# PEER tail: new overlay of the second-phase SBUF buffers, earlier loads of value group 1, and a re-spread schedule of the sample-row dots

A Trainium2 kernel in raw Bass, reviewed for correctness before it was run.

## The reference

~~~python
import math
import jax, jax.numpy as jnp
from jax import lax
import numpy as np
D_MODEL = 1024
BATCH = 1
SEQ = 512
DEPTH = 1
DEC_BATCH = 8
DEC_SEQ = 8
PAST_LEN = 4096
PAGE_SIZE = 128
MIX_WIDTH = D_MODEL
ML_WIDTH = MIX_WIDTH // 2
ML_HEADS = 4
ML_HD = ML_WIDTH // ML_HEADS
ML_CHUNK = 64
CONV_W = 4
RW_WIDTH = MIX_WIDTH - ML_WIDTH
RW_HD = 64
RW_HEADS = RW_WIDTH // RW_HD
DECAY_LORA = 64
AAA_LORA = 64
GATE_LORA = 128
PEER_HEADS = 8
N_KEYS = 128
N_EXPERTS = N_KEYS * N_KEYS
PEER_QDIM = 256
PEER_TOPK = 16
PEER_BLOCK = 128
NORM_EPS = 1e-6
ML_NORM_EPS = 1e-6
GN_EPS = RW_HD * 1e-5
M_INIT = -1e30
ML_COLS = 4 * ML_WIDTH + 2 * ML_HEADS
RW_COLS = 3 * RW_WIDTH + DECAY_LORA + AAA_LORA + GATE_LORA
IN_COLS = ML_COLS + RW_COLS
kernel_name = 'hymba_mlstm_rwkv7_peer_step'
def rmsnorm(x, g):
    xf = x.astype(jnp.float32)
    y = xf * lax.rsqrt(jnp.mean(xf * xf, axis=-1, keepdims=True) + NORM_EPS)
    return (y * g.astype(jnp.float32)).astype(x.dtype)
def head_norm(y, g, eps):
    mu = jnp.mean(y, axis=-1, keepdims=True)
    var = jnp.mean(jnp.square(y - mu), axis=-1, keepdims=True)
    y = (y - mu) * lax.rsqrt(var + eps)
    return y.reshape(y.shape[:2] + (-1,)) * g
def mlstm_chunkwise(q, k, v, ig, lf, C0, n0, m0):
    B, H, T, DH = q.shape
    L = math.gcd(T, ML_CHUNK)
    nc = T // L
    to_chunks = lambda a: jnp.moveaxis(a.reshape((B, H, nc, L) + a.shape[3:]), 2, 0)
    causal = jnp.tril(jnp.ones((L, L), dtype=bool))
    def chunk_step(carry, inp):
        C, n, m = carry
        qc, kc, vc, ic, fc = inp
        b = jnp.cumsum(fc, axis=-1)
        log_d = jnp.where(causal, b[..., :, None] - b[..., None, :] + ic[..., None, :], -jnp.inf)
        log_inter = b + m[..., None]
        m_t = jnp.maximum(log_inter, jnp.max(log_d, axis=-1))
        d = jnp.exp(log_d - m_t[..., None])
        s_inter = jnp.exp(log_inter - m_t)
        qk = jnp.einsum('bhtd,bhsd->bhts', qc, kc) * d
        num = s_inter[..., None] * jnp.einsum('bhtd,bhde->bhte', qc, C) + jnp.einsum('bhts,bhse->bhte', qk, vc)
        den = s_inter * jnp.einsum('bhtd,bhd->bht', qc, n) + jnp.sum(qk, axis=-1)
        h = num / jnp.maximum(jnp.abs(den), jnp.exp(-m_t))[..., None]
        m_new = m_t[..., -1]
        s_state = jnp.exp(b[..., -1] + m - m_new)
        w_chunk = jnp.exp(b[..., -1:] - b + ic - m_new[..., None])
        C_new = s_state[..., None, None] * C + jnp.einsum('bhs,bhsd,bhse->bhde', w_chunk, kc, vc)
        n_new = s_state[..., None] * n + jnp.einsum('bhs,bhsd->bhd', w_chunk, kc)
        return (C_new, n_new, m_new), h
    (C1, n1, m1), hs = lax.scan(chunk_step, (C0, n0, m0), tuple(to_chunks(a) for a in (q, k, v, ig, lf)))
    h = jnp.moveaxis(hs, 0, 2).reshape(B, H, T, DH)
    return h, C1, n1, m1
def mlstm_mixer(cols, conv0, C0, n0, m0, conv_w, conv_b, b_i, b_f, norm_g):
    B, T, _ = cols.shape
    qk_raw = cols[..., :2 * ML_WIDTH]
    v = cols[..., 2 * ML_WIDTH:3 * ML_WIDTH]
    o = cols[..., 3 * ML_WIDTH:4 * ML_WIDTH]
    ig = cols[..., 4 * ML_WIDTH:4 * ML_WIDTH + ML_HEADS] + b_i
    fg = cols[..., 4 * ML_WIDTH + ML_HEADS:] + b_f
    ext = jnp.concatenate([conv0, qk_raw], axis=1)
    qk = conv_b + sum(ext[:, j:j + T] * conv_w[j] for j in range(CONV_W))
    qk = jax.nn.silu(qk)
    heads = lambda a: a.reshape(B, T, ML_HEADS, ML_HD).transpose(0, 2, 1, 3)
    q = heads(qk[..., :ML_WIDTH])
    k = heads(qk[..., ML_WIDTH:]) * (ML_HD ** -0.5)
    h, C1, n1, m1 = mlstm_chunkwise(q, k, heads(v), ig.transpose(0, 2, 1),
                                    jax.nn.log_sigmoid(fg).transpose(0, 2, 1), C0, n0, m0)
    h = head_norm(h.transpose(0, 2, 1, 3), norm_g, ML_NORM_EPS) * jax.nn.sigmoid(o)
    return h, C1, n1, m1, ext[:, T:]
def rwkv7_mixer(cols, shift0, S0, mu, w0, w2, a0, a2, g2, k_k, k_a, r_k, gn_g, gn_b):
    B, T, _ = cols.shape
    W = RW_WIDTH
    prev = jnp.concatenate([shift0[:, None, :], cols[:, :-1]], axis=1)
    xs = cols + (prev - cols) * mu
    r, k, v = xs[..., :W], xs[..., W:2 * W], xs[..., 2 * W:3 * W]
    wd = xs[..., 3 * W:3 * W + DECAY_LORA]
    ad = xs[..., 3 * W + DECAY_LORA:3 * W + DECAY_LORA + AAA_LORA]
    gd = xs[..., 3 * W + DECAY_LORA + AAA_LORA:]
    w_log = -jax.nn.softplus(-(w0 + jnp.tanh(wd) @ w2)) - 0.5
    decay = jnp.exp(-jnp.exp(w_log))
    a = jax.nn.sigmoid(a0 + ad @ a2)
    g = jax.nn.sigmoid(gd) @ g2
    kk = k * k_k
    k = k * (1.0 + (a - 1.0) * k_a)
    heads = lambda t: t.reshape(B, T, RW_HEADS, RW_HD)
    r, k, v, kk, a, decay = map(heads, (r, k, v, kk, a, decay))
    kk = kk / jnp.maximum(jnp.linalg.norm(kk, axis=-1, keepdims=True), 1e-12)
    def step(S, inp):
        rt, wt, kt, vt, kkt, at = inp
        sa = jnp.einsum('bhvk,bhk->bhv', S, -kkt)
        S = S * wt[:, :, None, :] + sa[..., None] * (kkt * at)[:, :, None, :] + vt[..., None] * kt[:, :, None, :]
        return S, jnp.einsum('bhvk,bhk->bhv', S, rt)
    S1, ys = lax.scan(step, S0, tuple(jnp.swapaxes(t, 0, 1) for t in (r, decay, k, v, kk, a)))
    y = head_norm(jnp.swapaxes(ys, 0, 1), gn_g, GN_EPS) + gn_b
    y = y + (jnp.sum(r * k * r_k, axis=-1, keepdims=True) * v).reshape(B, T, W)
    return y * g, S1, cols[:, -1]
def peer(h, w_q, sub_keys, u_emb, v_emb):
    B, T, D = h.shape
    n = B * T
    n_blocks = -(-n // PEER_BLOCK)
    flat = jnp.pad(h.reshape(n, D), ((0, n_blocks * PEER_BLOCK - n), (0, 0))).reshape(n_blocks, PEER_BLOCK, D)
    def block(xb):
        q = (xb @ w_q).astype(jnp.float32).reshape(PEER_BLOCK, PEER_HEADS, 2, PEER_QDIM // 2)
        s = jnp.einsum('bhpd,hpkd->bhpk', q, sub_keys.astype(jnp.float32))
        sv, si = lax.top_k(s, PEER_TOPK)
        cand = (sv[:, :, 0, :, None] + sv[:, :, 1, None, :]).reshape(PEER_BLOCK, PEER_HEADS, PEER_TOPK * PEER_TOPK)
        cv, ci = lax.top_k(cand, PEER_TOPK)
        i1 = jnp.take_along_axis(si[:, :, 0], ci // PEER_TOPK, axis=-1)
        i2 = jnp.take_along_axis(si[:, :, 1], ci % PEER_TOPK, axis=-1)
        idx = i1 * N_KEYS + i2
        gate = jax.nn.softmax(cv, axis=-1)
        act = jax.nn.gelu(jnp.einsum('bhkd,bd->bhk', u_emb[idx], xb).astype(jnp.float32), approximate=False)
        return jnp.einsum('bhk,bhkd->bd', (gate * act).astype(v_emb.dtype), v_emb[idx])
    out = lax.map(block, flat)
    return out.reshape(-1, D)[:n].reshape(B, T, D).astype(h.dtype)
def hybrid_layer(x, C0, n0, m0, conv0, S0, shift0,
                 norm_mix_g, w_in, ml_conv_w, ml_conv_b, ml_b_i, ml_b_f, ml_norm_g,
                 rw_mu, rw_w0, rw_w2, rw_a0, rw_a2, rw_g2, rw_k_k, rw_k_a, rw_r_k, rw_gn_g, rw_gn_b,
                 w_out, norm_ffn_g, peer_w_q, peer_sub_keys, peer_u, peer_v):
    f32 = jnp.float32
    cols = (rmsnorm(x, norm_mix_g) @ w_in).astype(f32)
    ml_out, C1, n1, m1, conv1 = mlstm_mixer(cols[..., :ML_COLS], conv0.astype(f32), C0.astype(f32),
                                            n0.astype(f32), m0.astype(f32), ml_conv_w, ml_conv_b,
                                            ml_b_i, ml_b_f, ml_norm_g)
    rw_out, S1, shift1 = rwkv7_mixer(cols[..., ML_COLS:], shift0.astype(f32), S0.astype(f32), rw_mu,
                                     rw_w0, rw_w2, rw_a0, rw_a2, rw_g2, rw_k_k, rw_k_a, rw_r_k,
                                     rw_gn_g, rw_gn_b)
    mix = jnp.concatenate([ml_out, rw_out], axis=-1).astype(x.dtype)
    x = x + mix @ w_out
    x = x + peer(rmsnorm(x, norm_ffn_g), peer_w_q, peer_sub_keys, peer_u, peer_v)
    return x, (C1, n1, m1, conv1, S1, shift1)
def trunk(x, states, layer_weights, norm_final_g):
    new = [[] for _ in states]
    for l in range(DEPTH):
        lw = [w[l] for w in layer_weights]
        x, st = hybrid_layer(x, *[s[l] for s in states], *lw)
        for lst, s_new, s_old in zip(new, st, states):
            lst.append(s_new.astype(s_old.dtype))
    return rmsnorm(x, norm_final_g), [jnp.stack(lst) for lst in new]
def setup_inputs(seed: int = 0) -> dict:
    key = jax.random.key(seed)
    ks = iter(jax.random.split(key, 40))
    nrm = lambda shape, scale: scale * jax.random.normal(next(ks), shape, jnp.float32)
    unif = lambda shape, lo, hi: jax.random.uniform(next(ks), shape, jnp.float32, lo, hi)
    L = DEPTH
    return {
        'x_prompt': nrm((BATCH, SEQ, D_MODEL), 1.0),
        'x_sample': nrm((DEC_BATCH, DEC_SEQ, D_MODEL), 1.0),
        'state_mlstm_C': nrm((L, DEC_BATCH, ML_HEADS, ML_HD, ML_HD), 0.05),
        'state_mlstm_n': nrm((L, DEC_BATCH, ML_HEADS, ML_HD), 0.5),
        'state_mlstm_m': nrm((L, DEC_BATCH, ML_HEADS), 1.0),
        'state_mlstm_conv': nrm((L, DEC_BATCH, CONV_W - 1, 2 * ML_WIDTH), 1.0),
        'state_rwkv_S': nrm((L, DEC_BATCH, RW_HEADS, RW_HD, RW_HD), 0.3),
        'state_rwkv_shift': nrm((L, DEC_BATCH, RW_COLS), 1.0),
        'norm_mix_g': 1.0 + nrm((L, D_MODEL), 0.02),
        'w_in': nrm((L, D_MODEL, IN_COLS), D_MODEL ** -0.5),
        'ml_conv_w': nrm((L, CONV_W, 2 * ML_WIDTH), 0.5),
        'ml_conv_b': nrm((L, 2 * ML_WIDTH), 0.02),
        'ml_b_i': nrm((L, ML_HEADS), 0.1),
        'ml_b_f': unif((L, ML_HEADS), 3.0, 6.0),
        'ml_norm_g': 1.0 + nrm((L, ML_WIDTH), 0.02),
        'rw_mu': unif((L, RW_COLS), 0.0, 1.0),
        'rw_w0': unif((L, RW_WIDTH), -6.0, 1.0),
        'rw_w2': nrm((L, DECAY_LORA, RW_WIDTH), 0.1),
        'rw_a0': nrm((L, RW_WIDTH), 0.1),
        'rw_a2': nrm((L, AAA_LORA, RW_WIDTH), 0.1),
        'rw_g2': nrm((L, GATE_LORA, RW_WIDTH), GATE_LORA ** -0.5),
        'rw_k_k': 0.85 + nrm((L, RW_WIDTH), 0.02),
        'rw_k_a': 1.0 + nrm((L, RW_WIDTH), 0.02),
        'rw_r_k': nrm((L, RW_HEADS, RW_HD), 0.1),
        'rw_gn_g': 1.0 + nrm((L, RW_WIDTH), 0.02),
        'rw_gn_b': nrm((L, RW_WIDTH), 0.02),
        'w_out': nrm((L, MIX_WIDTH, D_MODEL), MIX_WIDTH ** -0.5),
        'norm_ffn_g': 1.0 + nrm((L, D_MODEL), 0.02),
        'peer_w_q': nrm((L, D_MODEL, PEER_HEADS * PEER_QDIM), D_MODEL ** -0.5),
        'peer_sub_keys': nrm((L, PEER_HEADS, 2, N_KEYS, PEER_QDIM // 2), (PEER_QDIM // 2) ** -0.5),
        'peer_u': nrm((L, N_EXPERTS, D_MODEL), D_MODEL ** -0.5),
        'peer_v': nrm((L, N_EXPERTS, D_MODEL), PEER_HEADS ** -0.5),
        'norm_final_g': 1.0 + nrm((D_MODEL,), 0.02),
    }
def reference(x_prompt, x_sample, state_mlstm_C, state_mlstm_n, state_mlstm_m, state_mlstm_conv,
              state_rwkv_S, state_rwkv_shift,
              norm_mix_g, w_in, ml_conv_w, ml_conv_b, ml_b_i, ml_b_f, ml_norm_g,
              rw_mu, rw_w0, rw_w2, rw_a0, rw_a2, rw_g2, rw_k_k, rw_k_a, rw_r_k, rw_gn_g, rw_gn_b,
              w_out, norm_ffn_g, peer_w_q, peer_sub_keys, peer_u, peer_v, norm_final_g):
    layer_weights = (norm_mix_g, w_in, ml_conv_w, ml_conv_b, ml_b_i, ml_b_f, ml_norm_g,
                     rw_mu, rw_w0, rw_w2, rw_a0, rw_a2, rw_g2, rw_k_k, rw_k_a, rw_r_k, rw_gn_g, rw_gn_b,
                     w_out, norm_ffn_g, peer_w_q, peer_sub_keys, peer_u, peer_v)
    f32 = jnp.float32
    z = lambda *s: jnp.zeros((DEPTH, BATCH) + s, f32)
    prompt_states = (z(ML_HEADS, ML_HD, ML_HD), z(ML_HEADS, ML_HD),
                     jnp.full((DEPTH, BATCH, ML_HEADS), M_INIT, f32), z(CONV_W - 1, 2 * ML_WIDTH),
                     z(RW_HEADS, RW_HD, RW_HD), z(RW_COLS))
    sample_states = (state_mlstm_C, state_mlstm_n, state_mlstm_m, state_mlstm_conv,
                     state_rwkv_S, state_rwkv_shift)
    y_prompt, (p_C, p_n, p_m, p_conv, p_S, p_shift) = trunk(x_prompt, prompt_states, layer_weights, norm_final_g)
    y_sample, (s_C, s_n, s_m, s_conv, s_S, s_shift) = trunk(x_sample, sample_states, layer_weights, norm_final_g)
    return (y_prompt, y_sample, p_C, p_n, p_m, p_conv, p_S, p_shift, s_C, s_n, s_m, s_conv, s_S, s_shift)
_drawn_inputs = setup_inputs
def setup_inputs(seed=0):
    import zlib
    import numpy as np
    out = dict(_drawn_inputs(seed))
    spreads = {}
    factors = {'ml_norm_g': 46.742,
     'rw_k_a': 2.697,
     'rw_gn_g': 44.13,
     'rw_gn_b': 42.78,
     'norm_final_g': 20.362,
     'rw_k_k': 8.036,
     'norm_ffn_g': 19.259,
     'rw_r_k': 3.825}
    for name, (base, spread) in spreads.items():
        noise = np.random.default_rng([zlib.crc32(name.encode()), seed]).standard_normal(out[name].shape)
        drawn = base * np.exp(spread * noise) if base else spread * noise
        out[name] = __import__('jax').numpy.asarray(drawn.astype(out[name].dtype))
    for name, factor in factors.items():
        out[name] = (out[name] * factor).astype(out[name].dtype)
    return out
~~~

## The kernel before

This version passed the check below.

Parts that the change does not touch are left out, as marked.

~~~python
import concourse.bass as bass
from concourse import mybir
from contextlib import ExitStack
import math
D = 1024
SEQ = 512
NB, NS = 8, 8
SAMP = NB * NS
NT = SEQ + SAMP
KD = D // 128
MLH = 4
NE = 128 * 128
PT = SEQ // 128
TILES = [(t * 128, 128) for t in range(PT)] + [(SEQ, SAMP)]
DS = SEQ - 64
FTILES = [(0, 128), (128, 128), (256, 128), (384, 64), (DS, 128)]
MCH = 128
RCH = 64
CW = 4
RT_TILES = 14
EXQ = 3 + SEQ + NB * (NS + 3)
EXR = 1 + SEQ + NB * (NS + 1)
HEADS, TOPK = 8, 16
GE = 4
EG = NE // 128 // GE
GU = 2
UG = NE // 128 // GU
ORDER = [4, 0, 1, 2, 3]
HEAD0 = 12
GROUPS_OF = [0, 16, 16, 13, 4]
TAIL = 3
G0 = [HEAD0 + sum(GROUPS_OF[:t]) for t in range(5)]
GATED_END = G0[4] + GROUPS_OF[4]
assert GATED_END + TAIL == UG
QUADS = [2] * 32 + [4 if j in (2, 6, 12) else 2 for j in range(13)] + [4] * 4
QUAD0 = [sum(QUADS[:j]) for j in range(len(QUADS) + 1)]
assert QUAD0[-1] == DS // 4
HEAD_DOTS, TAIL_DOTS = 8, 5
DOTS = [3 if j % 16 in (8, 14, 15) else 2 for j in range(32)] + [1 if q == 4 else 2 for q in QUADS[32:45]] + [3] * 4
DOT0 = [HEAD_DOTS + sum(DOTS[:j]) for j in range(len(DOTS) + 1)]
assert DOT0[-1] + TAIL_DOTS * TAIL == HEADS * TOPK
SLOTS = HEADS * TOPK
RING = 4
GC = 32
NCH = DS // GC
HN = NT // 2
NEG = -1.0e30
ML_END = 2056
PCOL = {}
_at = 0
for _n, _w in [("g_mix", 8), ("conv_w", 32), ("conv_b", 8), ("ml_g", 4), ("mu", 14), ("w0", 4), ("a0", 4),
               ("k_k", 4), ("k_a", 4), ("r_k", 4), ("gn_g", 4), ("gn_b", 4)]:
    PCOL[_n] = _at
    _at += _w
NPAR = _at
def hybrid_step(nc, xT_d, x_d, par_d, small_d, conv0_d, shift0_d, cn0_d, s0_d, w_in, w2_d, a2_d, g2_d,
                w_out, gffn_d, gfin_d, w_q, sub_d, pu, pu_rows, pv,
                y_o, cn_p_o, m_o, conv_o, s_p_o, shift_o, cn_s_o, s_s_o):
    f32 = mybir.dt.float32
    f32r = mybir.dt.float32r
    u32 = mybir.dt.uint32
    bf16 = mybir.dt.bfloat16
    ALU = mybir.AluOpType
    ACT = mybir.ActivationFunctionType
    AX = mybir.AxisListType
    ctx = ExitStack()
    with ctx:
        def sb(name, shape, dt=f32, scope=ctx):
            return scope.enter_context(nc.sbuf_tensor(name, shape, dt))
        def sem(name):
            return ctx.enter_context(nc.semaphore(name))
        bank = [ctx.enter_context(nc.psum_tensor(f"bank{i}", [128, 512], f32)) for i in range(8)]
# ... lines 73 to 153 left out
        NV = [sb("NV0", [128, 2, 64], scope=rwk)]
        X = {n: sb("rw_" + n, [128, NT], scope=rwk) for n in
             ["r", "k", "sw", "av", "cum", "En", "kk", "t", "gv", "d"]}
        tok4 = sb("tok4", [128, PT, 4, 128], scope=rwk)
        PAIR = ["be", "ka", "v", "reff", "y"]
# ... lines 159 to 161 left out
        XP = [even, odd]
        ARP = [sb("rw_AR", [128, 2, NT], scope=rwk)[:, :, :], cn0_flat[:, 0:2 * NT].rearrange("p (a n) -> p a n", a=2)]
# ... lines 164 to 166 left out
        XM = [[sb(f"XM{d}_{i}", [128, 2, 3, 64], scope=rwk) for i in range(2)] for d in range(4)]
        TB = [sb(f"TB{d}", [128, 2, 2, 64], scope=rwk) for d in range(4)]
        NV += [sb(f"NV{d}", [128, 2, 64], scope=rwk) for d in range(1, 4)]
        TS = [sb(f"TS{d}", [128, 2, 2, 64], scope=rwk) for d in range(4)]
# ... lines 171 to 173 left out
        PH = [sb(f"PH{i}", [128, 8, 64], scope=rwk) for i in range(2)]
        GtS = [sb(f"GtS{i}", [128, 8, 64], scope=rwk) for i in range(2)]
        PHS = [sb(f"PHS{i}", [128, 8, 64], scope=rwk) for i in range(2)]
# ... lines 177 to 181 left out
        gain = sb("gain", [128, D], scope=pe_sc)
        gate = sb("gate", [128, 5, HEADS * TOPK], scope=pe_sc)
        st = sb("st", [128, 5, 4], scope=pe_sc)
        xs = sb("xs", [128, D], scope=pe_sc)
        pick = sb("pick", [128, SLOTS], u32, scope=pe_sc)
        sdot = sb("sdot", [128, SLOTS], scope=pe_sc)
        slot1 = ExitStack()
        v_raw1 = sb("v_raw1", [128, GE * D], scope=slot1)
        v_hi1 = sb("v_hi1", [128, GE * D], f32r, scope=slot1)
        slot1.close()
        panels = ExitStack()
        wring = sb("wring", [128, 2, KD, 512], scope=panels)
        panels.close()
        u_raw = sb("u_raw", [128, 2, KD, GU * 128], scope=pe_sc)
        u_lo = sb("u_lo", [128, 2, KD, GU * 128], f32r, scope=pe_sc)
        acc = mixT
        xfT = mixT
# ... lines 199 to 201 left out
        w_out_sc.close()
        u_hi = sb("u_hi", [128, 2, KD, GU * 128], f32r, scope=first)
        xhi = sb("xhi", [128, KD, DS], f32r, scope=first)
        sb("gap0", [128, KD * 64], scope=first)
        sub_sc = ExitStack()
        subT = sb("subT", [128, 16, 128], scope=sub_sc)
        sub_sc.close()
        actb = sb("actb", [128, 2, GU, DS], scope=first)
        sb("gap1", [128, 2 * GU * 64], scope=first)
        early = ExitStack()
        qT = sb("qT", [128, 16, NT], scope=early)
# ... lines 213 to 217 left out
        def xf_rows(t):
            return xf[:, t % 2, :] if t < 4 else xs[:, :]
        gst = sb("gst", [128, 2, 128, GC], scope=first)
        hot_b = sb("hot_b", [128, 8, 128, 2], bf16, scope=first)
        hot_a = sb("hot_a", [128, 2, 2, 3, 128, 2], bf16, scope=first)
# ... lines 223 to 228 left out
        hot_sc = ExitStack()
        hot16 = sb("hot16", [128, 4096], bf16, scope=hot_sc)
        hot_sc.close()
        sca = sb("sca", [128, 3, 2048], scope=first)
        x1 = sca[:, :, :].rearrange("p t n -> p (t n)")[:, 0:5 * D].rearrange("p (t d) -> p t d", t=5)
        sc2 = sb("sc2", [128, 256], scope=first)
        sv = sb("sv", [128, 5, 16, 16], scope=first)
        si = sb("si", [128, 5, 16, 16], u32, scope=first)
        sif = sb("sif", [128, 2, HEADS, 16, 2], bf16, scope=first)
        lane16 = sb("lane16", [128, 16, 2], bf16, scope=first)
        cv = sb("cv", [128, HEADS, 16], scope=first)
        ci = sb("ci", [128, HEADS, 16], u32, scope=first)
        cab = sb("cab", [128, 2, HEADS * 16], u32, scope=first)
        cabf = sb("cabf", [128, 2, HEADS * 16], scope=first)
        cpos = sb("cpos", [128, 2, HEADS * 16], bf16, scope=first)
        isel = sb("isel", [128, 2, HEADS * 16], scope=first)
        mx8 = sb("mx8", [128, 2, HEADS], scope=first)
        first.close()
        rows_u = [sca[:, 1 + r // 2, D * (r % 2):D * (r % 2) + D] for r in range(RING)]
        second = ExitStack()
        v_lo1 = sb("v_lo1", [128, GE * D], f32r, scope=second)
        wts1 = sb("wts1", [128, GE, DS], scope=second)
        gring1 = sb("gring1", [128, NCH, GE, GC], scope=second)
        w_hi1 = sb("w_hi1", [128, GE, DS], f32r, scope=second)
        sb("gap2", [128, 768], scope=second)
        v_lo0 = sb("v_lo0", [128, GE * D], f32r, scope=second)
        w_lo0 = sb("w_lo0", [128, GE, DS], f32r, scope=second)
        w_lo1 = sb("w_lo1", [128, GE, DS], f32r, scope=second)
        sb("gap3", [128, 512], scope=second)
        wts0 = sb("wts0", [128, GE, DS], scope=second)
        gring0 = sb("gring0", [128, NCH, GE, GC], scope=second)
        w_hi0 = sb("w_hi0", [128, GE, DS], f32r, scope=second)
        sb("gap4", [128, 448], scope=second)
        rows_v = sb("rows_v", [128, RING, D], scope=second)
        v_raw0 = sb("v_raw0", [128, GE * D], scope=second)
        v_hi0 = sb("v_hi0", [128, GE * D], f32r, scope=second)
        v_raw, v_hi, v_lo = [v_raw0, v_raw1], [v_hi0, v_hi1], [v_lo0, v_lo1]
        wts, gring, w_hi, w_lo = [wts0, wts1], [gring0, gring1], [w_hi0, w_hi1], [w_lo0, w_lo1]
        x1_late = [v_raw0[:, D * t:D * t + D] for t in range(4)] + [v_raw1[:, 0:D]]
        sq_late = v_raw1[:, D:2 * D]
        accS = xs
        second.close()
        pe_sc.close()
        x1_d = nc.dram_tensor("residual_scratch", [NT, D], f32, kind="Internal").ap()
        act_d = nc.dram_tensor("act_scratch", [EG, 128, GE * DS], f32, kind="Internal").ap()
        gate_d = nc.dram_tensor("gate_scratch", [NCH, 128, 128, GC], f32, kind="Internal").ap()
        def pcol(name, t):
            return par[:, PCOL[name] + t:PCOL[name] + t + 1]
        s_par, s_x, s_w, s_init = sem("par_loaded"), sem("xT_loaded"), [sem("w_loaded0"), sem("w_loaded1")], sem("state_loaded")
        s_wif, s_wh = sem("w_gates_loaded"), [sem("w_half_loaded0"), sem("w_half_loaded1")]
        s_out, s_tail = sem("stores_done"), sem("tails_stored")
        s_ring = [sem("ring_loaded0"), sem("ring_loaded1")]
        s_x1 = sem("x_loaded")
        s_sub = sem("subkeys_loaded")
        s_v = [sem("v_loaded0"), sem("v_loaded1")]
        s_act = [sem("act_stored0"), sem("act_stored1")]
        s_gst = [sem("gates_stored0"), sem("gates_stored1")]
        s_x1s = sem("residual_stored")
        s_u = [sem("u_loaded0"), sem("u_loaded1")]
        s_grp = [sem("group_loaded0"), sem("group_loaded1")]
        s_row = [sem(f"row_gathered{r}") for r in range(RING)]
        c_dve, c_act, c_pool = sem("vector_step"), sem("scalar_step"), sem("gpsimd_step")
        s_const = sem("constants_ready")
# ... lines 292 to 299 left out
        JOBS = [("g", 0, 0, 36, 0)]
# ... lines 301 to 304 left out
        NF = len(JOBS)
        HALVES = [6, 0, 2, 4, 1, 3, 5]
        for i, half in enumerate(HALVES):
            JOBS += [("r", i, 128 * j, 128, 2 * half + j) for j in range(2)]
        NJ = len(JOBS)
        BESIDE = [(1, 1, 1, 1), (1, 1, 1, 1), (1, 1, 1, 1), (0, 0, 1, 1)]
        assert NF + sum(map(sum, BESIDE)) == NJ
        def main_samp(ap):
            return [ap[:, 0:SEQ], ap[:, SEQ:NT]]
        GROUPS = [[0, 1, 2, 3], [4]]
# ... lines 315 to 330 left out
        def _(sp):
# ... lines 332 to 395 left out
            sp.wait_ge(S("qproj_done"), 12)
            for g in range(2):
                sp.dma_start(u_raw[:, g, :, :], pu[g]).then_inc(s_u[g], 16)
            with sp.Fori(0, UG // 2 - 1) as i:
                for q in range(2):
                    sp.wait_ge(S(f"u_lo_ready{q}"), i + 1)
                    sp.sem_inc(S("u_slot_seen"), 1)
                    sp.dma_start(u_raw[:, q, :, :], pu[bass.ds(i * 2 + (2 + q), 1)].squeeze(0)).then_inc(s_u[q], 16)
            pv_g = pv.rearrange("(g e p) d -> g p e d", e=GE, p=128)
            gate_v = gate_d.rearrange("c p (g e) t -> g p c (e t)", e=GE)
            def load_values(q, v_src):
                sp.dma_start(v_raw[q][:, :].rearrange("p (e d) -> p e d", e=GE), v_src).then_inc(s_v[q], 16)
            def load_acts(q, a_src):
                sp.dma_start(wts[q][:, :, :].rearrange("p e n -> p (e n)"), a_src).then_inc(s_grp[q], 16)
            def load_gates(q, g_src):
                sp.dma_start(gring[q][:, :, :, :].rearrange("p c e t -> p c (e t)"), g_src).then_inc(s_grp[q], 16)
            sp.wait_ge(S("routed"), 5)
            sp.wait_ge(S("hk_done"), 4)
            load_values(0, pv_g[0])
            sp.wait_ge(S("gmat_done"), DS // 4)
            for q in range(2):
                sp.wait_ge(s_act[q], 16 * 2)
            load_acts(0, act_d[0])
            for q in range(2):
                sp.wait_ge(s_gst[q], 16 * (NCH // 2 + 1))
            load_gates(0, gate_v[0])
            for q in range(2):
                sp.wait_ge(S(f"u_lo_ready{q}"), UG // 2)
            load_values(1, pv_g[1])
            sp.wait_ge(S("dots_done"), 2 * GU + GU * UG)
            for q in range(2):
                sp.wait_ge(s_act[q], 16 * (UG // 2 + 1))
            load_acts(1, act_d[1])
            load_gates(1, gate_v[1])
            sp.dma_start(gain[:, :], gfin_d.partition_broadcast(128)).then_inc(s_x1, 16)
            with sp.Fori(0, EG // 2 - 1) as i:
                for q in range(2):
                    sp.wait_ge(S("w_lo_ready"), i * 2 + (q + 1))
                    sp.wait_ge(S("v_lo_ready"), i * 2 + (q + 1))
                    sp.sem_inc(S("v_slot_seen"), 1)
                    g = bass.ds(i * 2 + (2 + q), 1)
                    load_acts(q, act_d[g].squeeze(0))
                    load_gates(q, gate_v[g].squeeze(0))
                    load_values(q, pv_g[g].squeeze(0))
            sp.wait_ge(S("v_lo_ready"), EG)
            sp.wait_ge(s_x1s, 16 * 5)
            for t, (t0, n) in enumerate(FTILES):
                sp.dma_start(x1_late[t][0:n, :], x1_d[t0:t0 + n, :]).then_inc(s_x1, 16)
            for t, (t0, n) in enumerate(FTILES):
                sp.wait_ge(S("y_ready"), t + 1)
                sp.dma_start(y_o[t0:t0 + n, :], x1_late[t][0:n, :]).then_inc(s_out, 16)
            sp.wait_ge(s_out, 16 * (17 + 5))
        @block.gpsimd
        def _(pool):
            k = [0]
# ... lines 451 to 511 left out
            link(pool.memset(rst_m[:, SEQ:NT:NS], 0.0))
            link(pool.memset(qsX[:, :, :], 0.0))
            link(pool.memset(mcol[:, :, :, :], 1.0))
            link(pool.memset(mv[:, :, :], 1.0))
            link(pool.memset(den[:, :], 1.0))
            link(pool.memset(rst_r[:, :], 1.0))
            link(pool.memset(rst_r[:, 0:SEQ:RCH], 0.0))
            pool.memset(rst_r[:, SEQ:NT:NS], 0.0).then_inc(s_const, 1)
            pool.wait_ge(S("mix_ready"), 8)
            pool.iota(io128[:, :], pattern=[[1, 128]], base=0, channel_multiplier=0,
                      allow_small_or_imprecise_dtypes=True).then_inc(S("iota_ready"), 1)
            pool.wait_ge(S("iota_ready"), 1)
            def gather(s, dst, rows, used):
                if s >= RING:
                    pool.wait_ge(S(used), s - RING + 1)
                pool.indirect_dma_start(dst, None, rows[:, :], bass.IndirectOffsetOnAxis(pick[:, s:s + 1], 0)
                                        ).then_inc(s_row[s % RING], 16)
            pool.wait_ge(S("picked"), 1)
            for s in range(SLOTS):
                gather(s, rows_u[s % RING], pu_rows, "row_used")
            pool.wait_ge(S("row_used"), SLOTS)
            for s in range(SLOTS):
                gather(s, rows_v[:, s % RING, :], pv, "row_added")
        @block.scalar
        def _(act):
            k = [0]
            def link(ins):
                k[0] += 1
                ins.then_inc(c_act, 1)
                act.wait_ge(c_act, k[0])
            raised = {}
            def own(signal):
                raised[signal.name] = raised.get(signal.name, 0) + 1
                act.wait_ge(signal, raised[signal.name])
            act.wait_ge(s_x, 16)
            act.wait_ge(s_const, 1)
            for kt in range(KD):
                if kt >= 2:
                    act.wait_ge(s_sqf, kt - 1)
                act.activation(sq[:, kt % 2, :], xnT[:, kt, :], ACT.Square).then_inc(s_sq, 1)
                own(s_sq)
            act.wait_ge(s_sqf, KD)
            for dst, b in zip(main_samp(rb), (0, 1)):
# ... lines 555 to 772 left out
            for t, (t0, n) in enumerate(FTILES):
# ... lines 774 to 778 left out
                own(S("xfT_ready"))
            act.activation(xhi[:, :, :], xfT[:, :, 0:DS], ACT.Copy).then_inc(S("xhi_ready"), 1)
            for j in range(16):
                act.wait_ge(S("qproj_done"), j + 1)
# ... lines 783 to 787 left out
            for q in range(2):
                act.sem_inc(s_act[q], 16)
                act.sem_inc(s_gst[q], 16)
            def split_u(g):
                act.wait_ge(s_u[g % 2], 16 * (g // 2 + 1))
                act.wait_ge(S("dots_done"), GU * (g + 1))
                act.activation(u_hi[:, g % 2, :, :], u_raw[:, g % 2, :, :], ACT.Copy).then_inc(S("u_hi_ready"), 1)
            def gelu_tile(g, e):
                q, b = g % 2, 2 * (e % 2)
                if e == 0:
                    act.wait_ge(s_act[q], 16 * (g // 2 + 1))
                act.wait_ge(S("dots_done"), 2 * GU + GU * g + e + 1)
                act.activation(actb[:, q, e, :], bank[b][:, 0:DS], ACT.Gelu).then_inc(S("dot_banks_free"), 1)
            def store_acts(g):
                act.wait_ge(S("dot_banks_free"), GU * (g + 1) + 2)
                q = g % 2
                act.dma_start(act_d[g // 2][:, GU * DS * q:GU * DS * (q + 1)], actb[:, q, :, :].rearrange("p e n -> p (e n)")
                              ).then_inc(s_act[q], 16)
            def shift_exp(pos, t):
                n = FTILES[t][1]
                act.wait_ge(S("shifted"), pos + 1)
                act.activation(gate[0:n, t, :], gate[0:n, t, :], ACT.Exp).then_inc(S("gexp_ready"), 1)
            def copy_quad(quad):
# ... lines 811 to 818 left out
                if k % 8 == 7:
                    act.wait_ge(S("gmat_copied"), 2 + quad + 1)
                    act.dma_start(gate_d[c], gst[:, c % 2, :, :]).then_inc(s_gst[c % 2], 16)
            split_u(0)
            for g in range(HEAD0):
                split_u(g + 1)
                for e in range(GU):
                    gelu_tile(g, e)
                store_acts(g)
                if g == 4:
                    shift_exp(0, ORDER[0])
                if g == 8:
                    shift_exp(1, ORDER[1])
            for g in range(HEAD0, GATED_END):
                split_u(g + 1)
                first_q, last_q = QUAD0[g - HEAD0], QUAD0[g - HEAD0 + 1]
                half = (last_q - first_q) // 2
                for e in range(GU):
                    gelu_tile(g, e)
                    for quad in range(first_q + half * e, first_q + half * e + half):
                        copy_quad(quad)
                store_acts(g)
                for pos in range(2, 5):
                    if g == G0[pos - 1] + 8:
                        shift_exp(pos, ORDER[pos])
            def high_values(i, g):
                act.wait_ge(s_v[g % 2], i * 16 + 16 * (g // 2 + 1))
                act.activation(v_hi[g % 2][:, :], v_raw[g % 2][:, :], ACT.Copy).then_inc(S("v_hi_ready"), 1)
            def high_weights(i, g):
                act.wait_ge(S("weights_ready"), i * 2 + (g + 1))
                act.activation(w_hi[g % 2][:, :, :], wts[g % 2][:, :, :], ACT.Copy).then_inc(S("w_hi_ready"), 1)
            for g in range(GATED_END, UG):
                if g + 1 < UG:
                    split_u(g + 1)
                gelu_tile(g, 0)
                if g + 1 == UG:
                    high_values(0, 0)
                    high_weights(0, 0)
                gelu_tile(g, 1)
                store_acts(g)
            act.wait_ge(S("row_used"), SLOTS)
            act.activation(sdot[:, :], sdot[:, :], ACT.Gelu).then_inc(S("sample_acts"), 1)
            act.wait_ge(S("dots_done"), 2 * GU + GU * UG)
            high_values(0, 1)
            high_weights(0, 1)
            with act.Fori(0, EG // 2 - 1) as i:
                for g in range(2, 4):
                    act.wait_ge(S("sum_done"), i * 16 + 8 * (g + 1))
                    high_values(i, g)
                    high_weights(i, g)
            for t, (t0, n) in enumerate(FTILES):
                act.wait_ge(S("x2_ready"), t + 1)
                link(act.activation(sq_late[0:n, :], x1_late[t][0:n, :], ACT.Square, accum_out=st[0:n, t, 2:3]))
                act.activation(st[0:n, t, 3:4], st[0:n, t, 2:3], ACT.Sqrt, bias=eps_t[0:n, 0:1], scale=1.0 / D
                               ).then_inc(S("yrms_ready"), 1)
                own(S("yrms_ready"))
        @block.tensor
        def _(pe):
            mm = pe.matmul
            pe.wait_ge(s_const, 1)
            for kt in range(KD):
                pe.wait_ge(s_sq, kt + 1)
                mm(bank[0][:, :], ones[:, :], sq[:, kt % 2, 0:SEQ], start=kt == 0, stop=kt == KD - 1)
                mm(bank[1][:, 0:SAMP], ones[:, :], sq[:, kt % 2, SEQ:NT], start=kt == 0, stop=kt == KD - 1
                   ).then_inc(s_sqf, 1)
# ... lines 884 to 1078 left out
            for p in range(4):
# ... lines 1080 to 1082 left out
                for g, tiles in enumerate(GROUPS):
# ... lines 1084 to 1159 left out
                    R = [XM[d][(nst - 1) % 2] for d in range(nd)]
                    if n == 128:
# ... lines 1162 to 1186 left out
                        R = [XM[d][(nst + 1) % 2] for d in range(nd)]
# ... lines 1188 to 1312 left out
            def dots(i, step, g, e):
                q, b = g % 2, 2 * (e % 2)
                if e == 0:
                    pe.wait_ge(S(f"u_lo_ready{q}"), i * (step // 2) + (g // 2 + 1))
                pe.wait_ge(S("dot_banks_free"), i * (GU * step) + (GU * g + e + 1))
                es = slice(128 * e, 128 * e + 128)
                for kt in range(KD):
                    hi, lo = u_hi[:, q, kt, es], u_lo[:, q, kt, es]
                    xh, xl = xhi[:, kt, :], xlo[:, kt, :]
                    for m, (lhsT, rhs) in enumerate(((hi, xh), (hi, xl), (lo, xh))):
                        on = dict(start=kt == 0 and m == 0, stop=kt == KD - 1 and m == 2)
                        ins = mm(bank[b][:, 0:DS], lhsT, rhs[:, 0:DS], **on)
                ins.then_inc(S("dots_done"), 1)
            def gate_quad(i, t, k):
                pe.wait_ge(S("hots_ready"), i * 16 + (32 * t + k + 1))
# ... lines 1328 to 1332 left out
                ins.then_inc(S("gmat_done"), 1)
            pe.sem_inc(S("dots_done"), 2 * GU)
            pe.wait_ge(S("xlo_ready"), 1)
            with pe.Fori(0, HEAD0 // 2) as i:
                for q in range(2):
                    for e in range(GU):
                        dots(i, 2, q, e)
            for pos, t in enumerate(ORDER):
# ... lines 1341 to 1347 left out
                if pos < 3:
                    with pe.Fori(0, GROUPS_OF[pos] // 8) as i:
                        for j in range(8):
                            for e in range(GU):
                                dots(i, 8, G0[pos] + j, e)
                                gate_quad(i, t, 2 * j + e)
                else:
                    for g in range(G0[pos], G0[pos] + GROUPS_OF[pos]):
                        first_q, last_q = QUAD0[g - HEAD0], QUAD0[g - HEAD0 + 1]
                        half = (last_q - first_q) // 2
                        for e in range(GU):
                            dots(0, 8, g, e)
                            for quad in range(first_q + half * e, first_q + half * e + half):
                                gate_quad(0, t, quad - 32 * t)
            for g in range(GATED_END, UG):
                for e in range(GU):
                    dots(0, 8, g, e)
            pe.sem_inc(S("sum_done"), 2 * KD)
            pe.wait_ge(S("dot_banks_free"), GU * UG + 2)
            pe.wait_ge(S("gmat_copied"), DS // 4 + 2)
            def sums(i, g, first=False, last=False):
                q = g % 2
                pe.wait_ge(S("w_lo_ready"), i * 2 + (g + 1))
                pe.wait_ge(S("v_lo_ready"), i * 2 + (g + 1))
                for c in range(KD):
                    for e in range(GE):
                        vs = slice(D * e + 128 * c, D * e + 128 * c + 128)
                        hi, lo = v_hi[q][:, vs], v_lo[q][:, vs]
                        for m, (lhsT, rhs) in enumerate(((hi, w_hi), (hi, w_lo), (lo, w_hi))):
                            on = dict(start=first and e == 0 and m == 0, stop=last and e == GE - 1 and m == 2,
                                      skip_group_check=True)
                            ins = mm(bank[c][:, 0:DS], lhsT, rhs[q][:, e, :], **on)
# ... lines 1380 to 1394 left out
        def _(dve):
# ... lines 1396 to 1404 left out
            TT, TS_, STT = dve.tensor_tensor, dve.tensor_scalar, dve.scalar_tensor_tensor
# ... lines 1406 to 1508 left out
            def prep(p):
                P, AR = XP[p % 2], ARP[p % 2]
# ... lines 1511 to 1822 left out
            def top16(val, ind, src, tmp):
# ... lines 1824 to 1827 left out
                link(dve.max_index(ind[:, 8:16], val[:, 8:16], tmp))
            def split_u(g):
                dve.wait_ge(S("u_hi_ready"), g + 1)
                TT(u_lo[:, g % 2, :, :], u_raw[:, g % 2, :, :], u_hi[:, g % 2, :, :].bitcast(f32), ALU.subtract
                   ).then_inc(S(f"u_lo_ready{g % 2}"), 1)
            def sample_dot(s):
                dve.wait_ge(s_row[s % RING], 16 * (s // RING + 1))
                dve.tensor_tensor_reduce(rows_u[s % RING], rows_u[s % RING], xs[:, :], 1.0, 0.0, ALU.mult, ALU.add,
                                         sdot[:, s:s + 1]).then_inc(S("row_used"), 1)
            def between(pos, j):
                after = ORDER[pos + 1]
# ... lines 1839 to 1853 left out
            def one_hots(pos, t):
# ... lines 1855 to 1866 left out
                for k in range(n // 4):
# ... lines 1868 to 1885 left out
                    if quad + 1 - QUAD0[j] == 2:
                        split_u(HEAD0 + j + 1)
                    if quad + 1 == QUAD0[j + 1]:
                        for r in range(DOT0[j], DOT0[j + 1]):
                            sample_dot(r)
                        if pos < 4:
                            between(pos, j - (G0[pos] - HEAD0))
                        j += 1
                dve.wait_ge(S("hots_ready"), (t0 + n) // 4)
            cand = sca[:, 0, 0:112 * HEADS].rearrange("p (h c) -> p h c", h=HEADS)
            hot = hot16[:, :]
            def candidates(t):
                n = FTILES[t][1]
                link(dve.tensor_copy(sif[0:n, :, :, :, :], si[0:n, t, :, :].rearrange("p (h a) j -> p a h j", a=2).unsqueeze(4)
                                     .to_broadcast([n, 2, HEADS, 16, 2])))
                first_v, second_v = [sv[0:n, t, a:16:2, :] for a in range(2)]
                TT(cand[0:n, :, 0:64].rearrange("p h (a b) -> p h a b", a=4),
                   first_v[:, :, 0:4].unsqueeze(3).to_broadcast([n, HEADS, 4, 16]),
                   second_v.unsqueeze(2).to_broadcast([n, HEADS, 4, 16]), ALU.add)
                link(TT(cand[0:n, :, 64:112].rearrange("p h (a b) -> p h a b", a=12),
                        first_v[:, :, 4:16].unsqueeze(3).to_broadcast([n, HEADS, 12, 4]),
                        second_v[:, :, 0:4].unsqueeze(2).to_broadcast([n, HEADS, 12, 4]), ALU.add))
            def best_pairs(t, h):
                n = FTILES[t][1]
                top16(cv[0:n, h, :], ci[0:n, h, :], cand[0:n, h, :], sc2[0:n, 0:112])
            def gate_heads(t):
                n = FTILES[t][1]
                return n, gate[0:n, t, :].rearrange("p (h k) -> p h k", h=HEADS)
            def shift_gates(pos, t):
                n, gt = gate_heads(t)
                TT(gt, cv[0:n, :, :], cv[0:n, :, 0:1].to_broadcast([n, HEADS, 16]), ALU.subtract).then_inc(S("shifted"), 1)
                own(S("shifted"))
            def positions(t):
# ... lines 1919 to 1935 left out
            def place_keys(t):
                n = FTILES[t][1]
                hot5 = hot[0:n, :].rearrange("p (a h k j) -> p a h k j", a=2, h=HEADS, k=8)
                link(TT(hot5, hot5, sif[0:n, :, :, :, :].rearrange("p a h j r -> p a h (j r)").unsqueeze(3)
                        .to_broadcast([n, 2, HEADS, 8, 32]), ALU.mult))
            def sum_keys(t):
                n = FTILES[t][1]
                link(dve.tensor_reduce(isel[0:n, :, :].rearrange("p a (k r) -> p (a k) r", r=2),
                                       hot[0:n, :].rearrange("p (k j r) -> p k r j", k=128, j=16), AX.X, ALU.add))
            def norm_gates(pos, t):
# ... lines 1946 to 1948 left out
                link(dve.reciprocal(mx8[0:n, 1, :], mx8[0:n, 0, :]))
                TT(gt, gt, mx8[0:n, 1, :].unsqueeze(2).to_broadcast([n, HEADS, 16]), ALU.mult).then_inc(S("routed"), 1)
                own(S("routed"))
            def key_list(j, t):
# ... lines 1953 to 1961 left out
            dve.wait_ge(S("xhi_ready"), 1)
            TT(xlo[:, :, 0:DS], xfT[:, :, 0:DS], xhi[:, :, :].bitcast(f32), ALU.subtract).then_inc(S("xlo_ready"), 1)
            split_u(0)
            for j in (14, 15):
                dve.wait_ge(S("scores_done"), j + 1)
                for t in range(2):
                    key_list(j, t)
                split_u(j - 13)
                for t in range(2, 5):
                    key_list(j, t)
            dve.wait_ge(s_x1s, 16 * 5)
            split_u(3)
            candidates(4)
            for h in range(5):
                best_pairs(4, h)
            split_u(4)
            for h in range(5, 8):
                best_pairs(4, h)
            shift_gates(0, 4)
            positions(4)
            split_u(5)
            find_places(4)
            place_keys(4)
            split_u(6)
            sum_keys(4)
            norm_gates(0, 4)
# ... lines 1988 to 1991 left out
            for h in range(2):
                best_pairs(0, h)
            split_u(7)
            for h in range(2, 7):
                best_pairs(0, h)
            split_u(8)
            best_pairs(0, 7)
            shift_gates(1, 0)
            positions(0)
            find_places(0)
            split_u(9)
            place_keys(0)
            split_u(10)
            sum_keys(0)
            norm_gates(1, 0)
            for s in range(4):
                sample_dot(s)
            split_u(11)
            for s in range(4, HEAD_DOTS):
                sample_dot(s)
            split_u(12)
            for pos in range(1, 5):
                one_hots(pos, ORDER[pos])
            def sample_add(s):
                dve.wait_ge(s_row[s % RING], 16 * ((SLOTS + s) // RING + 1))
                if s:
                    dve.wait_ge(S("row_added"), s)
                    STT(out=accS[:, :], in0=rows_v[:, s % RING, :], scalar=sdot[:, s:s + 1], in1=accS[:, :], op0=ALU.mult,
                        op1=ALU.add).then_inc(S("row_added"), 1)
                else:
                    TS_(accS[:, :], rows_v[:, 0, :], sdot[:, 0:1], None, ALU.mult).then_inc(S("row_added"), 1)
            def weights(g):
                q = g % 2
                dve.wait_ge(s_grp[q], 32 * (g // 2 + 1))
                for e in range(GE):
                    w = wts[q][:, e, :].rearrange("p (c t) -> p c t", c=NCH)
                    ins = TT(w, w, gring[q][:, :, e, :], ALU.mult)
                ins.then_inc(S("weights_ready"), 1)
            def split_weights(g):
                q = g % 2
                dve.wait_ge(S("w_hi_ready"), g + 1)
                TT(w_lo[q][:, :, :], wts[q][:, :, :], w_hi[q][:, :, :].bitcast(f32), ALU.subtract).then_inc(S("w_lo_ready"), 1)
            def split_v(g):
                q = g % 2
                dve.wait_ge(S("v_hi_ready"), g + 1)
                TT(v_lo[q][:, :], v_raw[q][:, :], v_hi[q][:, :].bitcast(f32), ALU.subtract).then_inc(S("v_lo_ready"), 1)
            for g in range(GATED_END, UG):
                if g + 1 < UG:
                    split_u(g + 1)
                for r in range(TAIL_DOTS):
                    sample_dot(DOT0[-1] + TAIL_DOTS * (g - GATED_END) + r)
            dve.wait_ge(s_gst[0], 16 * (NCH // 2 + 1))
            split_v(0)
            weights(0)
            split_weights(0)
            dve.wait_ge(S("row_used"), SLOTS)
            dve.wait_ge(S("sample_acts"), 1)
            link(TT(sdot[:, :], sdot[:, :], gate[:, 4, :], ALU.mult))
            for g in range(EG):
                if g + 1 < EG:
                    weights(g + 1)
                for r in range(4):
                    if r == 2 and g + 1 < EG:
                        split_v(g + 1)
                        split_weights(g + 1)
                    sample_add(4 * g + r)
            for c in range(KD):
                dve.wait_ge(S("sum_done"), 2 * KD + 8 * (EG - 1) + c + 1)
                dve.tensor_copy(acc[:, c, 0:DS], bank[c][:, 0:DS]).then_inc(S("sum_banks_free"), 1)
            dve.wait_ge(s_x1, 16 * 11)
            for t, (t0, n) in enumerate(FTILES):
                if t < 4:
                    dve.wait_ge(S("back_done"), t + 1)
                else:
                    dve.wait_ge(S("row_added"), SLOTS)
                for half in range(2):
                    cs = slice(512 * half, 512 * half + 512)
# ... lines 2069 to 2077 left out
_OUTS = [("y", (NT, D)), ("cn_p", (128, MLH, 129)), ("m", (4, 1 + NB)), ("conv", (128, 8, 1 + NB, 3)),
         ("s_p", (128, 4, 64)), ("shift", (128, RT_TILES, 1 + NB)), ("cn_s", (128, MLH, NB, 129)),
         ("s_s", (128, 4, NB, 64))]
def kernel(**inputs):
# ... lines 2082 to 2084 left out
    I = {k: np.asarray(v) for k, v in inputs.items()}
# ... lines 2086 to 2096 left out
    sub = I["peer_sub_keys"][0].reshape(16, 128, 128).transpose(2, 0, 1)
    pu = I["peer_u"][0].reshape(UG, GU * 128, KD, 128).transpose(0, 3, 2, 1)
    ins = [("xT", x.T), ("x", x), ("par", par), ("small", small), ("conv0", conv0), ("shift0", shift0), ("cn0", cn0),
           ("s0", s0), ("w_in", I["w_in"][0]), ("w2", I["rw_w2"][0]), ("a2", I["rw_a2"][0]), ("g2", I["rw_g2"][0]),
# ... lines 2101 to 2104 left out
    for name, a in ins:
        a = np.ascontiguousarray(a)
        arrays["in_" + name] = a
        args.append(nc.dram_tensor("in_" + name, a.shape, mybir.dt.from_np(a.dtype), kind="ExternalInput").ap())
    for name, shape in _OUTS:
        args.append(nc.dram_tensor("out_" + name, shape, mybir.dt.float32, kind="ExternalOutput").ap())
# ... lines 2111 to 2126 left out
~~~

## The change

The change shortens the hand-over from the u-side dots to the value sums. Acts and gates of group 1 are loaded before the last dots finish, so `wts1`, `gring1`, `w_lo1`, `w_hi1` and `rows_v` move over regions that die at suitable times, and each load waits for the signal that frees its region. Ten more sample-row dots move into the gated groups, which leaves five for the tail. ScalarE splits value group 0 one group earlier, and value group 1 as soon as the dots are done.

~~~diff
--- before.py
+++ after.py
@@ -34,12 +34,12 @@
 assert GATED_END + TAIL == UG
 QUADS = [2] * 32 + [4 if j in (2, 6, 12) else 2 for j in range(13)] + [4] * 4
 QUAD0 = [sum(QUADS[:j]) for j in range(len(QUADS) + 1)]
 assert QUAD0[-1] == DS // 4
-HEAD_DOTS, TAIL_DOTS = 8, 5
-DOTS = [3 if j % 16 in (8, 14, 15) else 2 for j in range(32)] + [1 if q == 4 else 2 for q in QUADS[32:45]] + [3] * 4
+HEAD_DOTS, TAIL_DOTS = 8, [3, 2]
+DOTS = [4 if j % 16 > 11 else 2 for j in range(32)] + [1 if q == 4 else 2 for q in QUADS[32:45]] + [3] * 4
 DOT0 = [HEAD_DOTS + sum(DOTS[:j]) for j in range(len(DOTS) + 1)]
-assert DOT0[-1] + TAIL_DOTS * TAIL == HEADS * TOPK
+assert DOT0[-1] + sum(TAIL_DOTS) == HEADS * TOPK
 SLOTS = HEADS * TOPK
 RING = 4
 GC = 32
 NCH = DS // GC
@@ -246,21 +246,22 @@
         first.close()
         rows_u = [sca[:, 1 + r // 2, D * (r % 2):D * (r % 2) + D] for r in range(RING)]
         second = ExitStack()
         v_lo1 = sb("v_lo1", [128, GE * D], f32r, scope=second)
-        wts1 = sb("wts1", [128, GE, DS], scope=second)
-        gring1 = sb("gring1", [128, NCH, GE, GC], scope=second)
+        rows_v = sb("rows_v", [128, RING, D], scope=second)
         w_hi1 = sb("w_hi1", [128, GE, DS], f32r, scope=second)
-        sb("gap2", [128, 768], scope=second)
+        sb("gap2", [128, 256], scope=second)
         v_lo0 = sb("v_lo0", [128, GE * D], f32r, scope=second)
         w_lo0 = sb("w_lo0", [128, GE, DS], f32r, scope=second)
-        w_lo1 = sb("w_lo1", [128, GE, DS], f32r, scope=second)
+        wts1 = sb("wts1", [128, GE, DS], scope=second)
         sb("gap3", [128, 512], scope=second)
         wts0 = sb("wts0", [128, GE, DS], scope=second)
         gring0 = sb("gring0", [128, NCH, GE, GC], scope=second)
         w_hi0 = sb("w_hi0", [128, GE, DS], f32r, scope=second)
         sb("gap4", [128, 448], scope=second)
-        rows_v = sb("rows_v", [128, RING, D], scope=second)
+        gring1 = sb("gring1", [128, NCH, GE, GC], scope=second)
+        w_lo1 = sb("w_lo1", [128, GE, DS], f32r, scope=second)
+        sb("gap5", [128, 512], scope=second)
         v_raw0 = sb("v_raw0", [128, GE * D], scope=second)
         v_hi0 = sb("v_hi0", [128, GE * D], f32r, scope=second)
         v_raw, v_hi, v_lo = [v_raw0, v_raw1], [v_hi0, v_hi1], [v_lo0, v_lo1]
         wts, gring, w_hi, w_lo = [wts0, wts1], [gring0, gring1], [w_hi0, w_hi1], [w_lo0, w_lo1]
@@ -413,21 +414,21 @@
             sp.wait_ge(S("hk_done"), 4)
             load_values(0, pv_g[0])
             sp.wait_ge(S("gmat_done"), DS // 4)
             for q in range(2):
-                sp.wait_ge(s_act[q], 16 * 2)
+                sp.wait_ge(s_act[q], 16 * 3)
             load_acts(0, act_d[0])
             for q in range(2):
                 sp.wait_ge(s_gst[q], 16 * (NCH // 2 + 1))
             load_gates(0, gate_v[0])
+            load_acts(1, act_d[1])
+            sp.wait_ge(S("row_used"), SLOTS)
+            load_gates(1, gate_v[1])
             for q in range(2):
                 sp.wait_ge(S(f"u_lo_ready{q}"), UG // 2)
             load_values(1, pv_g[1])
-            sp.wait_ge(S("dots_done"), 2 * GU + GU * UG)
             for q in range(2):
                 sp.wait_ge(s_act[q], 16 * (UG // 2 + 1))
-            load_acts(1, act_d[1])
-            load_gates(1, gate_v[1])
             sp.dma_start(gain[:, :], gfin_d.partition_broadcast(128)).then_inc(s_x1, 16)
             with sp.Fori(0, EG // 2 - 1) as i:
                 for q in range(2):
                     sp.wait_ge(S("w_lo_ready"), i * 2 + (q + 1))
@@ -529,8 +530,9 @@
             pool.wait_ge(S("picked"), 1)
             for s in range(SLOTS):
                 gather(s, rows_u[s % RING], pu_rows, "row_used")
             pool.wait_ge(S("row_used"), SLOTS)
+            pool.wait_ge(S("dots_done"), 2 * GU + GU * UG)
             for s in range(SLOTS):
                 gather(s, rows_v[:, s % RING, :], pv, "row_added")
         @block.scalar
         def _(act):
@@ -851,16 +853,19 @@
                 if g + 1 < UG:
                     split_u(g + 1)
                 gelu_tile(g, 0)
                 if g + 1 == UG:
-                    high_values(0, 0)
                     high_weights(0, 0)
                 gelu_tile(g, 1)
                 store_acts(g)
+                if g + 2 == UG:
+                    high_values(0, 0)
+            act.wait_ge(S("dots_done"), 2 * GU + GU * UG)
+            high_values(0, 1)
             act.wait_ge(S("row_used"), SLOTS)
             act.activation(sdot[:, :], sdot[:, :], ACT.Gelu).then_inc(S("sample_acts"), 1)
-            act.wait_ge(S("dots_done"), 2 * GU + GU * UG)
-            high_values(0, 1)
+            for q in range(2):
+                act.wait_ge(s_act[q], 16 * (UG // 2 + 1))
             high_weights(0, 1)
             with act.Fori(0, EG // 2 - 1) as i:
                 for g in range(2, 4):
                     act.wait_ge(S("sum_done"), i * 16 + 8 * (g + 1))
@@ -2034,13 +2039,12 @@
             def split_v(g):
                 q = g % 2
                 dve.wait_ge(S("v_hi_ready"), g + 1)
                 TT(v_lo[q][:, :], v_raw[q][:, :], v_hi[q][:, :].bitcast(f32), ALU.subtract).then_inc(S("v_lo_ready"), 1)
-            for g in range(GATED_END, UG):
-                if g + 1 < UG:
-                    split_u(g + 1)
-                for r in range(TAIL_DOTS):
-                    sample_dot(DOT0[-1] + TAIL_DOTS * (g - GATED_END) + r)
+            for j in range(2):
+                split_u(GATED_END + j + 1)
+                for r in range(sum(TAIL_DOTS[:j]), sum(TAIL_DOTS[:j + 1])):
+                    sample_dot(DOT0[-1] + r)
             dve.wait_ge(s_gst[0], 16 * (NCH // 2 + 1))
             split_v(0)
             weights(0)
             split_weights(0)
~~~

## The check

The check is the build for the chip, then a run in the instruction-level simulator with its race detector on. The run must end, and the outputs must be finite and agree with the reference within bounds. The ways it can end:

A. it passes
B. a data race: two accesses to the same memory (SBUF, PSUM or DRAM) that nothing orders, a PSUM bank conflict among them
C. a semaphore race: a wait that different increments can meet, or an increment or clear that is not ordered with a wait and can change what the wait sees
D. deadlock or hang: instructions wait on each other for ever, whether the build finds the cycle, the simulator stops, or the run times out
E. NaN or inf turns up in an output or on the way
F. wrong values: finite, but they differ from the reference by more than the check allows
G. a read of memory that was never written or still holds another tile's data, or an access out of bounds
H. the build refuses the kernel: no space, an operand or instruction that the hardware rules do not allow, or a check of the builder such as low-precision accumulation
I. the chip stops the program with an error

## The review, before the run

Offsets below are fp32 words per partition from the common base of `first` and `second`.

**Overlay.**
- In `first`, `u_hi` is 0–4096, `xhi` 4096–7680, `gap0` to 8192, `actb` 8192–9984 and `gap1` to 10240.
- The position of `gst` is partly hidden, but the old ordering fixes it. `v_lo0` (10240–14336) waited only for `s_gst[0]`, and `wts0` at 18432 is loaded after `gmat_done` but before the `s_gst` waits. So `gst` must be 10240–18432.
- After the change, `rows_v` is 4096–8192, `w_hi1` 8192–9984, `wts1` 16128–17920, `gring1` 24256–26048 and `w_lo1` 26048–27840. `v_raw0` stays at 28352, and the total size is unchanged.

**`rows_v` over `xhi` and `gap0`.** The last readers are the dots on TensorE. The pool now waits `dots_done` ≥ 2·2 + 2·64 = 132. TensorE raises 4 + 128 = 132, so this is the final value. TensorE needs nothing from the pool at that stage, so no cycle forms.

**`wts1` over the second half of `gst`.** `load_acts(1, act_d[1])` follows both waits `s_gst[q] >= 16 * (NCH // 2 + 1)` = 128. The count is 16 initial plus seven stores per buffer, so every store out of `gst` has finished. `xlo` is declared in hidden lines, but it cannot lie here. It needs at least 3584 words, and its neighbours were already overwritten before the last dot.

**DRAM `act_d[1]`.** It holds groups 2 and 3. `s_act[q]` reaches 48 after the initial 16 and two stores: g=0,2 for q=0 and g=1,3 for q=1. `gelu_tile` waits for the earlier store before it reuses `actb[q]`, so one semaphore never has two stores in flight. The raised wait of 16·3 is exact.

**`gring1` and `w_lo1` over the old `rows_v` region.** The old gathers into this region were gated on `row_used` = 128. SP now waits for the same value before `load_gates(1, ...)`. VectorE waits for it before it can reach `split_weights(1)`. Both are at least as strict as before.

**`w_hi1` over `actb`.** ScalarE waits `s_act[q]` ≥ 16·33 for both q. That is 16 initial plus 32 stores, and `store_acts(63)` has already been issued. Removing the SP `dots_done` wait is harmless: the later `s_act` waits imply it for the `gain` load and the loop.

**`v_hi1` over `u_lo`, `v_lo1` over `u_hi`.** `high_values(0, 1)` still follows `dots_done` ≥ 132, and `split_v(1)` follows `v_hi_ready` ≥ 2.

**Earlier `high_values(0, 0)`.** It now runs after g=62. It still waits for `s_v[0]`, which SP raises only after `routed` ≥ 5 and `hk_done` ≥ 4. The gelu of group 62 also depends on `split_u(62)`, which VectorE issues after all of `one_hots`.

**Dot schedule.** The first 32 entries sum to 2·(12·2 + 4·4) = 80, then 23 and 12. With 8 head dots `DOT0[-1]` is 123, and the tail adds 3 + 2 for 128. The tail splits groups 62 and 63; `one_hots` ends at 61. Each slot is computed once.

**Deadlock.**
- VectorE finishes dots 123–127 after `split_u(63)`, which needs ScalarE only up to the start of g=62.
- SP then passes `row_used` and `u_lo_ready`.
- ScalarE blocks at g=63 on `weights_ready` ≥ 1. That needs `split_v(0)`, whose `v_hi_ready` was raised at g=62, and `s_grp[0]` ≥ 32, which does not depend on the `row_used` wait.
- TensorE can run dots(63,1) meanwhile: it needs `dot_banks_free` ≥ 128, met by the presumed initial 2 plus 126 gelus through group 62.
- `high_values(0, 1)` waits for `s_v[1]`, whose load needs only VectorE's finished work.

**Counts in the value loop.** `s_grp[1]` still gets 16 + 16 before the wait for 32, and 32 per later trip. `s_row` thresholds are unchanged.

**Numerics, dtypes, PSUM.** The arithmetic, operand dtypes and bank use are the same. `rows_v` and `wts1` are written in full before any read.

The place that deserves least trust is the early load into `wts1`, because the declarations between `qT` and `gst` are not shown. The earlier orderings leave no room for another live buffer there.

Chances: A 88%, B 6%, C 1%, D 2%, E 0.5%, F 1%, G 0.5%, H 0.5%, I 0.5%.

Forecast: A.

## The result

The version passed the check. It also gave the right result on a Trainium2 chip.

## An earlier try

An earlier version of this change failed with a semaphore race:

~~~text
SemaphoreRace: Pool (I-966) increments semaphore 127:row_gathered2 from 512 to 528 and is not ordered after DVE (I-15580)'s wait for it >= 512, which can be met by Pool (I-952) (incremented it to 512) and also by this update: on hardware the wait may pass after either.
~~~

From that version to this one:

~~~diff
--- before.py
+++ after.py
@@ -524,18 +524,19 @@
             pool.wait_ge(S("iota_ready"), 1)
             def gather(s, dst, rows, used):
                 if s >= RING:
                     pool.wait_ge(S(used), s - RING + 1)
                 pool.indirect_dma_start(dst, None, rows[:, :], bass.IndirectOffsetOnAxis(pick[:, s:s + 1], 0)
                                         ).then_inc(s_row[s % RING], 16)
             pool.wait_ge(S("picked"), 1)
             for s in range(SLOTS):
                 gather(s, rows_u[s % RING], pu_rows, "row_used")
+            pool.wait_ge(S("row_used"), SLOTS)
             pool.wait_ge(S("dots_done"), 2 * GU + GU * UG)
             for s in range(SLOTS):
                 gather(s, rows_v[:, s % RING, :], pv, "row_added")
         @block.scalar
         def _(act):
             k = [0]
             def link(ins):
                 k[0] += 1
                 ins.then_inc(c_act, 1)
~~~

## Which parts matter

Each of these was run through the same check:

- the change without its part at lines 417 to 422 (from `sp.wait_ge(s_act[q], 16 * 2)`) of the kernel before: deadlocked ("DeadlockException: Deadlock detected! / simulate(): machine quiescent with 11 timeline(s) still parked — deadlock: /   core 0 I-10839: parked on SemWait { wait: SyncWait { sync_type: semaphore, id: 156, ant_name: Some("w_lo_ready"), wait_mode: sem_ge_imm, wait_value: Some(2), wait_reg: None }, receive_overhead_ns: 12 }")
- the change without its part at lines 425 to 429 (from `sp.wait_ge(S("dots_done"), 2 * GU + GU * UG)`) of the kernel before: failed with a data race ("RaceCondition: Single-core race (core 0) / WRITE(wts1) without proper synchronization with prior op WRITE(wts1) that updates group_loaded1 to 16, but this WRITE only waited on group_loaded1 >= 0. Both are SDMA packets (numbered per (queue, engine) ring, over the whole run, in the order their producers registered them): prior is packets on HWDGE queue of SP (qSPDynamicHW) engines 0,1,2,3,4,5,6,7,8,9,10,11,12,13,14,15 (#127 on engine 0); current is packets on HWDGE queue of SP (qSPDynamicHW) engines 0,1,2,3,4,5,6,7,8,9,10,11,12,13,14,15 (#130 on engine 0):")

## Why

The version passes, and two runs with a part left out plus an earlier try show which pieces carry it.

**`row_gathered` across the two gather loops.** The u-rows and the value rows use the same four semaphores. The first loop raises each to 512 (32 gathers of 16). VectorE's `sample_dot(126)` waits for `row_gathered2` at 16·(126 // 4 + 1) = 512. Value gather s=2 takes the same semaphore to 528, and `gather` has no wait of its own while `s < RING`.

The earlier try had only `pool.wait_ge(S("dots_done"), 2 * GU + GU * UG)` between the loops. In the tail, VectorE issues `split_u(62)`, dots 123–125, `split_u(63)`, then dots 126 and 127. TensorE's last dots need `split_u(63)`, so `dots_done` of 132 covers dots 124 and 125 but not 126 or 127. That fits the report, which names ring 2. The final version also keeps `pool.wait_ge(S("row_used"), SLOTS)`, which only `sample_dot(127)` completes. The earlier try differs by that line alone, so it decides this point.

**`rows_v` over `xhi`.** `row_used` does not cover TensorE's last reads of `xhi`. The added wait does: 4 + 2·64 = 132 is the final count. Dropping this wait was not run.

**Group 1's two loads.** They moved from after the `dots_done` wait to just after `load_gates(0, ...)`. Both halves of the move are needed.

Without the added early loads, nothing loads the acts and gates of group 1. In VectorE's order, `weights(1)`, which waits for `s_grp[1]` ≥ 32, stands before `split_weights(1)`, which raises `w_lo_ready` to 2. On SP, the `q=1` turn of the first `Fori` trip waits for `w_lo_ready` ≥ 2 before issuing the next loads on `s_grp[1]`. VectorE thus waits for a load behind SP's wait, and SP waits for work behind VectorE's wait. The reported park on `w_lo_ready` with value 2 fits; the message does not name the engine, and TensorE's `sums` for group 1 makes the same wait.

With the late loads left in as well, `wts1` is written twice with no wait on `s_grp[1]` between, which is the reported race. That run says nothing separate about the removed `dots_done` wait. By the code, the following `s_act` waits of 16·33 cover it, because the last store follows the last gelu, which follows the last dots.

**`gring1` over the old `rows_v` region.** `sp.wait_ge(S("row_used"), SLOTS)` precedes `load_gates(1, gate_v[1])`, the same condition the old gathers had there. Its removal alone was not run.

**`act_d[1]`.** It needs two stores per buffer, 16·3 = 48. `gmat_done` of 112 comes after dots of group 60, which need gelu (59,0). That gelu had already waited for `s_act[1]` ≥ 480; group 58's gelu waited for 480 on `s_act[0]`. The wait is right as a count but already implied here, so leaving it at 16·2 would probably have done no harm (not run).

**ScalarE's new order.** `high_values(0, 0)` now follows `store_acts(62)`. VectorE's `split_v(0)` precedes `weights(0)`, so `v_hi_ready` must be raised before ScalarE stops for `weights_ready` in g=63. `high_values(0, 1)` waits for a load that SP issues after `row_used` and `u_lo_ready`. VectorE raises both without needing ScalarE past g=62. No cycle remains.

**Not settled.** The exact neighbours of each overlaid buffer are partly inferred from the old orderings, and no run isolates the ScalarE reordering or the dot schedule.

## On a chip

The chip run also gave the right result, which agrees with the pass. One correct run cannot show that a missing order would have been noticed. The Trainium skill, "DMA: Bandwidth & Descriptors", says each of up to 16 engines posts its own increment, so only the full count means the data has landed; the waits on `s_grp` and `s_row` here are for full counts.

## The review in hindsight

The forecast of a pass was right. The deciding steps were closing each overlay with a wait and count: `dots_done` at 132 for `xhi`, `s_act` at 16·33 for `actb`, and `row_used` at 128 for `gring1`. The deadlock trace through `high_values(0, 0)`, `split_v(0)` and `weights_ready` was also sound.

There is one real thin spot. On the gathers the review closes the semaphore with "`s_row` thresholds are unchanged." Unchanged thresholds do not show that the second loop's increments come after the first loop's waits. What shows it is the retained `pool.wait_ge(S("row_used"), SLOTS)`, because `gather` skips its own wait for the first four slots. The review never names that line as the guard, and the earlier try failed on exactly that point.

It placed least trust in the early load into `wts1`. The wait order there is good; the only race reported on `wts1` came from a run that kept the late load beside the early one.

## What to carry to other kernels

When a buffer moves and its guard is changed to suit the new region, check whether the old wait also ordered the reuse of a semaphore. In the earlier try, `dots_done` stood in for `row_used`, and the last two sample dots lost their order against the next gathers.

When loads move earlier, check that each is issued exactly once: none gave a deadlock here, and two gave a data race.
